# A change to a kernel

A Trainium2 kernel in Tile. Each change is traced through the code before it is run; then its result is given, and at the end why.

## The inputs

From the reference program:

~~~python
D_MODEL = 1024
BATCH = 1
SEQ = 1024
DEPTH = 1
DEC_BATCH = 8
DEC_SEQ = 4
PAST_LEN = 8192
PAGE_SIZE = 128
D_MIX = D_MODEL
D_CONV = D_MIX // 2
CONV_HEADS = 8
D_POOL = D_MIX - D_CONV
POOL_WINDOWS = (2, 4, 8, 16)
N_POOL_GROUPS = len(POOL_WINDOWS)
POOL_GC = D_POOL // N_POOL_GROUPS
POOL_MAX = max(POOL_WINDOWS)
CONV_W = 3
D_IN = 4 * D_CONV + 2 * D_POOL
EPS = 1e-6
kernel_name = "hymba_conv_pool_decoder_step"
_drawn_inputs = setup_inputs
def setup_inputs(seed: int = 0) -> dict:
    key = jax.random.key(seed)
    ks = jax.random.split(key, 12)
    f32 = jnp.float32
    x_prompt = jax.random.normal(ks[0], (BATCH, SEQ, D_MODEL), f32)
    x_sample = jax.random.normal(ks[1], (DEC_BATCH, DEC_SEQ, D_MODEL), f32)
    state_conv = jax.random.normal(ks[2], (DEPTH, DEC_BATCH, CONV_W - 1, D_CONV), f32)
    state_pool = jax.random.normal(ks[3], (DEPTH, DEC_BATCH, POOL_MAX - 1, D_POOL), f32)
    norm_g = 1.0 + 0.02 * jax.random.normal(ks[4], (DEPTH, D_MODEL), f32)
    w_in = jax.random.normal(ks[5], (DEPTH, D_MODEL, D_IN), f32) * D_MODEL ** -0.5
    conv_w = jax.random.normal(ks[6], (DEPTH, CONV_W, D_CONV), f32) * CONV_W ** -0.5
    pool_w = jax.random.normal(ks[7], (DEPTH, N_POOL_GROUPS, POOL_GC, POOL_GC), f32) * POOL_GC ** -0.5
    pool_scale = 1.0 + 0.02 * jax.random.normal(ks[8], (DEPTH, D_POOL), f32)
    w_out = jax.random.normal(ks[9], (DEPTH, D_MIX, D_MODEL), f32) * D_MIX ** -0.5
    final_g = 1.0 + 0.02 * jax.random.normal(ks[10], (D_MODEL,), f32)
    return {"x_prompt": x_prompt, "x_sample": x_sample,
            "state_conv": state_conv, "state_pool": state_pool,
            "norm_g": norm_g, "w_in": w_in, "conv_w": conv_w, "pool_w": pool_w,
            "pool_scale": pool_scale, "w_out": w_out, "final_g": final_g}
def setup_inputs(seed=0):
    import zlib
    import numpy as np
    out = dict(_drawn_inputs(seed))
    spreads = {}
    factors = {}
    for name, (base, spread) in spreads.items():
        noise = np.random.default_rng([zlib.crc32(name.encode()), seed]).standard_normal(out[name].shape)
        drawn = base * np.exp(spread * noise) if base else spread * noise
        out[name] = __import__('jax').numpy.asarray(drawn.astype(out[name].dtype))
    for name, factor in factors.items():
        out[name] = (out[name] * factor).astype(out[name].dtype)
    return out
~~~

## The kernel

This version passes the check below.

~~~python
from contextlib import ExitStack
import concourse.bass as bass
import concourse.tile as tile
from concourse import mybir
from concourse._compat import with_exitstack
F32 = mybir.dt.float32
F32R = mybir.dt.float32r
AF = mybir.ActivationFunctionType
ALU = mybir.AluOpType
ET = mybir.EngineType
P = 128
D = 1024
KD = D // P
KH = KD // 2
SEQ = 1024
NB, NS = 8, 4
NSAMP = NB * NS
TOK = SEQ + NSAMP
NT = 3
TN = TOK // NT
NG = 4
NJ = 4
TAPS = 3
PM = 16
NWARM = 10
EPS = 1e-6
PAIRS = [(("v", 0), ("zb", 0)), (("c", 0), ("u", 0)), (("za", 0), ("b", 0)),
         (("v", 3), ("zb", 3)), (("c", 1), ("u", 1)), (("za", 1), ("b", 1)),
         (("v", 2), ("zb", 2)), (("c", 2), ("u", 2)), (("za", 2), ("b", 2)),
         (("v", 1), ("zb", 1)), (("c", 3), ("u", 3)), (("za", 3), ("b", 3))]
NP = len(PAIRS)
M_ORDER = [t for pair in PAIRS for t in pair]
NF = 2
M_BASE = {"b": 0, "c": 512, "u": 1024, "za": 1536, "v": 2048, "zb": 2560}
E_ORDER = [0, 4, 7, 1, 6, 2, 5, 3]
WF = NF * P + 1
NTT = 5
T0 = NTT * P
TC = TOK - T0
NTOK = (TOK + P - 1) // P
C_CW = 0
C_PS = C_CW + TAPS * NJ
C_CNT = C_PS + NG
C_FG = C_CNT + PM
C_ALL = C_FG + KD
@with_exitstack
def trunk(ctx, tc, xt, xres, xct, w_first, w_in, w_out, pool_w, par, fg, sconv, spool,
          yt, yc_out, nconv_p, npool_p, nconv_s, npool_s):
    nc = tc.nc
    cst = ctx.enter_context(tc.tile_pool(name="cst", bufs=1))
    xp = ctx.enter_context(tc.tile_pool(name="xp", bufs=1))
    wp = ctx.enter_context(tc.tile_pool(name="wp", bufs=1))
    tp = ctx.enter_context(tc.tile_pool(name="tp", bufs=9))
    sp = ctx.enter_context(tc.tile_pool(name="sp", bufs=3))
    sm = ctx.enter_context(tc.tile_pool(name="sm", bufs=2))
    ps = ctx.enter_context(tc.tile_pool(name="ps", bufs=8, space=bass.MemoryType.PSUM))
    cols = [slice(n * TN, (n + 1) * TN) for n in range(NT)]
    both = slice(0, 2 * TN)
    MUL, ADD, SUB = ALU.mult, ALU.add, ALU.subtract
    n0, n1, n2 = cols
    vt = nc.vector.tensor_tensor
    def tmp(name, dtype=F32):
        return tp.tile([P, TOK], dtype, tag="tmp", name=name)
    def snap(name):
        return sp.tile([P, TN], F32, tag="snap", name=name)
    def bank(name):
        return ps.tile([P, 512], F32, tag="ps", name=name)
    def xtile(tag, name):
        return xp.tile([P, 2, KH, TN], F32R, tag=tag, name=name)
    wz = nc.const_aps.tensor(1.0, [P, 512], mybir.dt.bfloat16)
    pw = bank("warm")
    for _ in range(NWARM):
        nc.tensor.matmul(pw, wz[:, 0:P], wz, start=True, stop=True)
    raw = {2: xp.tile([P, KD, TN], F32, tag="xa", name="raw_2"),
           1: xp.tile([P, KD, TN], F32, tag="xc", name="raw_1"),
           0: xp.tile([P, KD, TN], F32, tag="xd", name="raw_0")}
    wfraw = wp.tile([P, KD, WF], F32, tag="wraw", name="wfraw")
    def load_x(n, k, m):
        nc.sync.dma_start(raw[n][:, k:k + m, :], xt[:, n * KD + k:n * KD + k + m, :])
    GROUPS = ((0, 1), (1, 2), (3, 2), (5, 3))
    for k, m in GROUPS:
        nc.sync.dma_start(wfraw[:, k:k + m, :], w_first[:, k:k + m, :])
        for n in (2, 0):
            load_x(n, k, m)
    for k in (0, 4):
        load_x(1, k, 4)
    wraw = {}
    def load_w(p):
        t = wp.tile([P, 4, KH * P], F32, tag="wraw", name=f"wraw_{p}")
        nc.sync.dma_start(t, w_in[:, 2 * p - 2:2 * p].rearrange("p t (h k) c -> p (t h) (k c)", h=2))
        wraw[p] = t
    eps = cst.tile([P, 1], F32, name="eps")
    nc.vector.memset(eps, EPS)
    warm = cst.tile([P, 1], F32, name="warm")
    nc.scalar.activation(warm[:, 0:1], eps, AF.Sqrt)
    ones = tmp("ones")[:, :P]
    nc.vector.memset(ones, 1.0)
    one = cst.tile([P, 1], F32, name="one")
    nc.vector.memset(one, 1.0)
    onesr = cst.tile([P, P], F32R, name="onesr")
    nc.vector.tensor_copy(onesr, ones)
    ident = sm.tile([P, 19 * NB], F32, tag="swin", name="ident")[:, :P]
    nc.gpsimd.memset(ident, 0.0)
    nc.gpsimd.affine_select(out=ident, in_=ident, compare_op=ALU.not_equal, fill=1.0, base=0,
                            pattern=[[-1, P]], channel_multiplier=1)
    ss = cst.tile([P, NTOK], F32, name="ss")
    nc.vector.memset(ss, 1.0)
    part = cst.tile([P, C_ALL], F32, name="part")
    scb = cst.tile([P, NJ, 6 * NB], F32, name="scb")
    spb = cst.tile([P, NG, 19 * NB], F32, name="spb")
    vb = cst.tile([P, PM + TOK], F32, name="vb")
    nc.vector.memset(vb[:, 0:PM], 0.0)
    up = cst.tile([P, 2 + TOK], F32, name="up")
    nc.vector.memset(up[:, 0:2], 0.0)
    ncp = cst.tile([P, NJ, 2], F32, name="ncp")
    npp = cst.tile([P, NG, PM - 1], F32, name="npp")
    R = cst.tile([P, TOK], F32, name="R")
    R2 = cst.tile([P, TOK], F32, name="R2")
    gain = cst.tile([P, KD], F32, name="gain")
    def split2(hi, lo, src):
        nc.scalar.activation(hi, src, AF.Copy)
        nc.vector.tensor_tensor(lo, src, hi.bitcast(F32), op=ALU.subtract)
    def split(dst, src):
        split2(dst[:, 0], dst[:, 1], src)
    A11, A12, A22 = xtile("xe", "A11"), xtile("xf", "A12"), xtile("xg", "A22")
    A21 = xtile("xb", "A21")
    pl = [xtile("xh", "pl_0"), xtile("xi", "pl_1")]
    blocks = {(0, 0): A11, (0, 1): A12, (1, 0): A21, (1, 1): A22, (2, 0): pl[0], (2, 1): pl[1]}
    def split_x(n, k, g):
        dst, src = blocks[n, k // KH], raw[n][:, k]
        hi, lo = (dst[:, a, k % KH] for a in range(2))
        nc.scalar.activation(hi, src, AF.Copy, scale=g)
        nc.vector.scalar_tensor_tensor(lo, src, g, hi.bitcast(F32), op0=MUL, op1=SUB)
    def wtile(i, shape, name, dtype=F32R):
        return wp.tile(shape, dtype, tag=f"wt{i}", name=name)
    w0 = [wtile(h, [P, 2, KH, 2 * P], f"w0_{h}") for h in range(2)]
    def prep_w0(k0, m):
        for h in range(2):
            a, b = max(k0, h * KH), min(k0 + m, (h + 1) * KH)
            if a < b:
                q = slice(a - h * KH, b - h * KH)
                split2(w0[h][:, 0, q], w0[h][:, 1, q], wfraw[:, a:b, :2 * P])
    pm = {}
    def project_first(n, k):
        if k == 0:
            for i in range(2):
                pm[i, n] = bank(f"pm_{i}_{n}")[:, :TN]
        for s, (a, b) in enumerate(((0, 0), (1, 0), (0, 1))):
            for i in range(2):
                nc.tensor.matmul(pm[i, n], w0[k // KH][:, a, k % KH, i * P:(i + 1) * P],
                                 blocks[n, k // KH][:, b, k % KH],
                                 start=k == 0 and s == 0, stop=k == KD - 1 and s == 2)
    unit = {}
    slot = {}
    tw = {}
    def make_t(p, steps=(0, 1)):
        w = wraw[p]
        if 0 in steps:
            tw[p] = wp.tile([P, 4, KH * P], F32, tag="tw", name=f"tw_{p}")
        t = tw[p]
        if 0 in steps:
            vt(t[:, 0:2], w[:, 2:4], w[:, 0::2], op=SUB)
        if 1 in steps:
            vt(t[:, 2], w[:, 3], t[:, 0], op=SUB)
            vt(t[:, 3], w[:, 1], t[:, 2], op=SUB)
    def make_unit(p, u):
        if p not in slot:
            q = slot[p - 1]
            slot[p] = {"a": q["spare"], "d": q["a"], "c": q["c"], "b": q["d"], "spare": q["b"]}
        t = wtile(slot[p][u], [P, 2, 2, KH * P], f"w{u}_{p}")
        src = {"a": wraw, "b": wraw, "c": tw, "d": tw}[u][p][:, 0:2 if u in "ac" else 4][:, -2:]
        split(t, src)
        unit[p, u] = t
    WHERE = {"B21": ("a", 1), "B11": ("a", 0), "B12": ("b", 0), "B22": ("b", 1),
             "T1": ("c", 0), "T3": ("c", 1), "T2": ("d", 0), "T4": ("d", 1)}
    def block(pt, p, w, x, first, last):
        u, i = WHERE[w]
        t = unit[p, u]
        seq = [(k, a, b) for k in range(KH) for a, b in ((0, 1), (1, 0))]
        seq += [(k, 0, 0) for k in range(KH)]
        for s, (k, a, b) in enumerate(seq):
            nc.tensor.matmul(pt, t[:, a, i, k * P:(k + 1) * P], x[:, b, k],
                             start=first and s == 0, stop=last and s == len(seq) - 1,
                             skip_group_check=True)
    def load_rows(t, xk):
        nc.sync.dma_start(xk, xres[t * P:(t + 1) * P])
        return xk
    def square_rows(t, xk):
        nc.scalar.activation(xk, xk, AF.Square, accum_out=ss[:, t:t + 1])
    REST = 2 * TN - T0
    def squares_head(acc):
        sh = tmp("sq_h")[:, :KD * REST].rearrange("p (k c) -> p k c", k=KD)
        nc.scalar.activation(sh, raw[1][:, :, TN - REST:], AF.Square)
        return sh
    def sums_head(acc, sh):
        vt(sh[:, :4], sh[:, :4], sh[:, 4:], op=ADD)
        vt(sh[:, :2], sh[:, :2], sh[:, 2:4], op=ADD)
        vt(acc[:, :REST], sh[:, 0], sh[:, 1], op=ADD)
    def squares_last():
        sq = []
        for k in range(0, KD, 3):
            t = tmp(f"sq_{k}").rearrange("p (k c) -> p k c", c=TN)[:, :min(3, KD - k)]
            nc.scalar.activation(t, raw[2][:, k:min(k + 3, KD)], AF.Square)
            sq.append(t)
        return sq
    def sums_last(acc, sq):
        out = acc[:, REST:TC]
        vt(sq[0], sq[0], sq[1], op=ADD)
        vt(sq[0][:, :2], sq[0][:, :2], sq[2], op=ADD)
        yield
        vt(out, sq[0][:, 0], sq[0][:, 1], op=ADD)
        vt(out, out, sq[0][:, 2], op=ADD)
    def sums_rest(acc):
        pt = bank("rest")
        for t in range(NTT, NTOK):
            m = min(P, TOK - t * P)
            i = t - NTT
            nc.tensor.matmul(pt[:m, i:i + 1], acc[:, i * P:i * P + m], one, start=True, stop=True)
        nc.scalar.copy(ss[:, NTT:NTOK - 1], pt[:, :NTOK - 1 - NTT])
        nc.scalar.copy(ss[:NSAMP, NTOK - 1:], pt[:NSAMP, NTOK - 1 - NTT:NTOK - NTT])
    def rows():
        mru = sm.tile([P, 3, NTOK], F32, tag="mru", bufs=1, name="mru")
        ms, r, u = mru[:, 0], mru[:, 1], mru[:, 2]
        nc.vector.tensor_scalar(ms, ss, 1.0 / D, EPS, op0=ALU.mult, op1=ALU.add)
        nc.scalar.activation(u, ms, AF.Sqrt)
        nc.vector.reciprocal(r, u)
        nc.vector.tensor_tensor(u, ms, r, op=ALU.mult)
        nc.vector.tensor_tensor(u, u, r, op=ALU.mult)
        nc.vector.tensor_scalar(u, u, -0.5, 1.5, op0=ALU.mult, op1=ALU.add)
        nc.vector.tensor_tensor(r, r, u, op=ALU.mult)
        rh = sm.tile([P, NTOK], F32R, tag="rh", bufs=1, name="rh")
        nc.scalar.activation(rh, r, AF.Copy)
        vt(u, r, rh.bitcast(F32), op=ALU.subtract)
        dh, dl = (tp.tile([P, TOK], F32R, tag="tmp", name=f"diag_{a}") for a in range(2))
        for t in range(NTOK):
            m = min(P, TOK - t * P)
            nc.scalar.activation(dh[:, t * P:t * P + m], ident[:, :m], AF.Copy, scale=rh[:, t:t + 1].bitcast(F32))
            nc.vector.tensor_scalar(dl[:, t * P:t * P + m], ident[:, :m], u[:, t:t + 1], None, op0=ALU.mult)
        return dh, dl
    def rows_out(diag):
        for n in range(NT):
            pt = bank(f"pr_{n}")[:, :TN]
            for a in (1, 0):
                nc.tensor.matmul(pt, onesr, diag[a][:, cols[n]], start=a == 1, stop=a == 0)
            nc.scalar.copy(R[:, cols[n]], pt)
        nc.scalar.activation(R2, R, AF.Square)
    def sums_row(sums, name):
        w = sums.shape[1]
        pt = bank(f"pr_{name}")[:, :w]
        two = [tp.tile([P, TOK], F32R, tag="tmp", name=f"two_{a}_{name}")[:, :w] for a in range(2)]
        split2(two[0], two[1], sums)
        for a in (1, 0):
            nc.tensor.matmul(pt, onesr, two[a], start=a == 1, stop=a == 0)
        return pt
    def rows_rsqrt(out, pt, name):
        t = tp.tile([P, 512], F32, tag="tmp", name=f"rt_{name}")[:, :pt.shape[1]]
        nc.scalar.activation(t, pt, AF.Sqrt, scale=1.0 / D, bias=eps[:, 0:1])
        nc.vector.reciprocal(out, t)
        nc.vector.scalar_tensor_tensor(t, pt, D * EPS, out, op0=ALU.add, op1=ALU.mult)
        nc.vector.tensor_tensor(t, t, out, op=ALU.mult)
        nc.vector.tensor_scalar(t, t, -0.5 / D, 1.5, op0=ALU.mult, op1=ALU.add)
        nc.vector.tensor_tensor(out, out, t, op=ALU.mult)
    def silu(z):
        nc.scalar.activation(z, z, AF.Silu)
    done = []
    spill = []
    def finish_mix(m, name):
        done.append(m)
        if len(done) < KD:
            d = tc.dram_tile([P, TOK], F32, name=f"spill_{name}")
            nc.sync.dma_start(d, m)
            spill.append(d)
    pooled = {}
    szb = {}
    pws = cst.tile([P, 2, NG, P], F32R, name="pws")
    def after_v(g):
        w = 2 << g
        nc.scalar.copy(spb[:, g, 15 * NB:], vb[:, PM + SEQ:])
        nc.scalar.copy(npp[:, g, :], vb[:, PM + SEQ - 15:PM + SEQ])
        a, sa = vb, spb[:, g, :]
        bufs = [tmp(f"win_{g}_{z}") for z in range(min(g + 1, 2))]
        sbufs = [sm.tile([P, 19 * NB], F32, tag="swin", name=f"swin_{g}_{z}") for z in range(min(g + 1, 2))]
        st = 0
        for l in range(g + 1):
            s = 1 << l
            lo2 = 2 * s
            o, so = bufs[l % 2], sbufs[l % 2]
            nc.vector.tensor_tensor(o[:, lo2:PM + SEQ], a[:, lo2:PM + SEQ], a[:, lo2 - s:PM + SEQ - s], op=ALU.add)
            st += s
            nc.vector.tensor_tensor(so[:, st * NB:], sa[:, st * NB:], sa[:, (st - s) * NB:(19 - s) * NB], op=ALU.add)
            a, sa = o, so
        pt = tmp(f"pl_{g}")
        nc.vector.scalar_tensor_tensor(pt[:, 0:SEQ], a[:, PM:PM + SEQ], 1.0 / w, vb[:, PM:PM + SEQ],
                                       op0=ALU.mult, op1=ALU.subtract)
        nc.vector.scalar_tensor_tensor(pt[:, SEQ:], sa[:, 15 * NB:], 1.0 / w, spb[:, g, 15 * NB:],
                                       op0=ALU.mult, op1=ALU.subtract)
        e = w - 1
        ft = sm.tile([P, PM], F32, tag="first", bufs=1, name=f"first_{g}")
        nc.vector.tensor_tensor(ft[:, :e], a[:, PM:PM + e], part[:, C_CNT:C_CNT + e], op=ALU.mult)
        nc.vector.tensor_tensor(pt[:, 0:e], ft[:, :e], vb[:, PM:PM + e], op=ALU.subtract)
        two = [tmp(f"pooled_{g}_{a}", F32R) for a in range(2)]
        split2(two[0], two[1], pt)
        pooled[g] = two
    def pool_linear(g):
        m = tmp(f"yb_{g}")
        for n in range(NT):
            pt = bank(f"pp_{g}_{n}")
            for s, (a, b) in enumerate(((0, 1), (1, 0), (0, 0))):
                nc.tensor.matmul(pt[:, :TN], pws[:, a, g, :], pooled[g][b][:, cols[n]],
                                 start=(s == 0), stop=(s == 2))
            nc.vector.scalar_tensor_tensor(m[:, cols[n]], pt[:, :TN], part[:, C_PS + g:C_PS + g + 1],
                                           szb[g][:, cols[n]], op0=ALU.mult, op1=ALU.mult)
        finish_mix(m, f"b_{g}")
    keep = {}
    def after_u(j):
        nc.scalar.copy(scb[:, j, 2 * NB:], up[:, 2 + SEQ:])
        nc.scalar.copy(ncp[:, j, :], up[:, SEQ:SEQ + 2])
        yc = tmp(f"yc_{j}")
        cw = [part[:, C_CW + 4 * t + j:C_CW + 4 * t + j + 1] for t in range(TAPS)]
        nc.scalar.activation(yc[:, :SEQ], up[:, 0:SEQ], AF.Copy, scale=cw[0])
        nc.scalar.activation(yc[:, SEQ:], scb[:, j, 0:NSAMP], AF.Copy, scale=cw[0])
        for t in (1, 2):
            nc.vector.scalar_tensor_tensor(yc[:, :SEQ], up[:, t:t + SEQ], cw[t], yc[:, :SEQ],
                                           op0=ALU.mult, op1=ALU.add)
            nc.vector.scalar_tensor_tensor(yc[:, SEQ:], scb[:, j, t * NB:t * NB + NSAMP], cw[t],
                                           yc[:, SEQ:], op0=ALU.mult, op1=ALU.add)
        vt(yc, yc, R, op=MUL)
        keep["yc"] = yc
    def strassen(p, S1, S2, S3, S4, hooks):
        (q, j), (_, _) = PAIRS[p]
        if q == "v":
            left = vb[:, PM:]
            right = szb[j] = tmp(f"szb_{j}")
            scale = R
        elif q == "c":
            left, right = tmp(f"t_{j}"), tmp(f"um_{j}")
            scale = R2
        else:
            left, right = tmp(f"z_{j}"), tmp(f"y_{j}")
            scale = R
        def plain(i, name):
            pt = bank(name)[:, :TN]
            block(pt, p, ("B11", "B12")[i], pl[0], True, False)
            block(pt, p, ("B21", "B22")[i], pl[1], False, True)
            return pt
        a = bank(f"a_{p}")[:, :TN]
        s1 = snap(f"s1_{p}")
        block(a, p, "B11", A11, True, False)
        nc.scalar.copy(s1, a)
        b = bank(f"b_{p}")[:, :TN]
        block(b, p, "T2", S2, True, False)
        t1 = snap(f"t1_{p}")
        vt(t1, b, s1, op=ADD)
        c = bank(f"c_{p}")[:, :TN]
        block(c, p, "T1", S1, True, False)
        hooks.get("rest", lambda: None)()
        pL = plain(0, f"l_{p}")
        hooks.get("rows", lambda: None)()
        vt(left[:, n2], pL, scale[:, n2], op=MUL)
        block(a, p, "B21", A12, False, True)
        vt(left[:, n0], a, scale[:, n0], op=MUL)
        block(b, p, "T3", S3, False, False)
        t2 = snap(f"t2_{p}")
        vt(t2, b, s1, op=ADD)
        vt(right[:, n1], c, t2, op=ADD)
        hooks["early"]()
        pR = plain(1, f"r_{p}")
        if q == "v":
            vt(right[:, n2], pR, R[:, n2], op=MUL)
        elif q == "c":
            vt(up[:, 2 + 2 * TN:], pR, left[:, n2], op=MUL)
        else:
            nc.scalar.copy(right[:, n2], pR)
        hooks["middle"]()
        block(b, p, "T4", A22, False, True)
        vt(left[:, n1], b, s1, op=ADD)
        vt(left[:, n1], left[:, n1], scale[:, n1], op=MUL)
        block(c, p, "B22", S4, False, True)
        vt(right[:, n0], c, t1, op=ADD)
        hooks["late"]()
        if q == "v":
            after_v(j)
            vt(right[:, both], right[:, both], R[:, both], op=MUL)
            silu(right)
        elif q == "c":
            vt(up[:, 2:2 + 2 * TN], right[:, both], left[:, both], op=MUL)
            after_u(j)
        else:
            silu(left)
            vt(left, left, keep["yc"], op=MUL)
            vt(right, right, left, op=MUL)
            finish_mix(right, f"a_{j}")
    szb[0] = tmp("szb_0")
    heads = [vb[:, PM:], szb[0]]
    with tc.manual_schedule(engines={ET.PE, ET.Activation, ET.DVE, ET.Pool}):
        for k0, m in GROUPS:
            prep_w0(k0, m)
            for k in range(k0, k0 + m):
                for n in (2, 0):
                    split_x(n, k, wfraw[:, k, 2 * P:])
                    project_first(n, k)
        nc.vector.tensor_copy(gain.rearrange("p (k o) -> p k o", o=1), wfraw[:, :, 2 * P:])
        gk = [gain[:, k:k + 1] for k in range(KD)]
        load_w(1)
        nc.sync.dma_start(part, par)
        xk = [load_rows(t, q[:, :D]) for t, q in enumerate((R, R2, up[:, 2:]))]
        slot[1] = {"a": 2, "b": 3, "d": 4, "c": 0}
        slot[2] = {"a": 1, "d": 2, "c": 0, "b": 4, "spare": 3}
        acc = tmp("acc")
        for k in range(KD):
            split_x(1, k, gk[k])
            project_first(1, k)
        sh = squares_head(acc)
        S3f, S2f, S1f = raw[1][:, :KH], raw[1][:, KH:], raw[0][:, :KH]
        vt(S3f, raw[0][:, :KH], raw[1][:, :KH], op=SUB)
        make_unit(1, "a")
        for k in range(KH):
            nc.scalar.activation(S3f[:, k], S3f[:, k], AF.Copy, scale=gk[k])
        for k in range(KH):
            nc.vector.scalar_tensor_tensor(S2f[:, k], S2f[:, k], gk[KH + k], S3f[:, k], op0=MUL, op1=SUB)
        make_t(1)
        make_unit(1, "b")
        for i in range(2):
            nc.scalar.copy(heads[i][:, n2], pm[i, 2])
        sq = squares_last()
        make_unit(1, "d")
        S2 = xtile("xa", "S2")
        split(S2, S2f)
        S3 = xtile("xb", "S3")
        split(S3, S3f)
        make_unit(1, "c")
        x34 = wtile(1, [P, 2, D], "x34", F32)
        xk += [load_rows(t, x34[:, t - 3]) for t in (3, 4)]
        load_w(2)
        for k in range(KH):
            nc.vector.scalar_tensor_tensor(S1f[:, k], S1f[:, k], gk[k], S2f[:, k], op0=MUL, op1=ADD)
        for t in (3, 4, 2):
            square_rows(t, xk[t])
        t_0, um = tmp("t_0"), up[:, 2:]
        def plain1(i):
            pt = bank(f"lr{i}_1")[:, :TN]
            block(pt, 1, ("B11", "B12")[i], pl[0], True, False)
            block(pt, 1, ("B21", "B22")[i], pl[1], False, True)
            return pt
        pL = plain1(0)
        pa, pb, pc = (bank(f"{q}_1")[:, :TN] for q in "abc")
        s1, t1, t2 = (snap(f"{q}_1") for q in ("s1", "t1", "t2"))
        block(pa, 1, "B11", A11, True, False)
        nc.scalar.copy(s1, pa)
        pR = plain1(1)
        block(pa, 1, "B21", A12, False, True)
        S4f = [tp.tile([P, 2, TN], F32, tag="tmp", name=f"S4f_{h}") for h in range(2)]
        for k in range(KH):
            nc.vector.scalar_tensor_tensor(S4f[k // 2][:, k % 2], raw[0][:, KH + k], gk[KH + k], S2f[:, k],
                                           op0=MUL, op1=SUB)
        S1 = xtile("xc", "S1")
        split(S1, S1f)
        make_unit(2, "a")
        for n in (0, 1):
            for i in range(2):
                nc.scalar.copy(heads[i][:, cols[n]], pm[i, n])
        block(pb, 1, "T2", S2, True, False)
        vt(t1, pb, s1, op=ADD)
        S4 = xtile("xd", "S4")
        for h in range(2):
            ks = slice(2 * h, 2 * h + 2)
            split2(S4[:, 0, ks], S4[:, 1, ks], S4f[h])
        block(pc, 1, "T1", S1, True, False)
        nc.scalar.copy(t_0[:, n2], pL)
        make_t(2, (0,))
        nc.scalar.copy(t_0[:, n0], pa)
        block(pb, 1, "T3", S3, False, False)
        vt(t2, pb, s1, op=ADD)
        vt(um[:, n1], pc, t2, op=ADD)
        make_t(2, (1,))
        make_unit(2, "d")
        for t in range(2):
            square_rows(t, xk[t])
        block(pb, 1, "T4", A22, False, True)
        vt(t_0[:, n1], pb, s1, op=ADD)
        make_unit(2, "c")
        block(pc, 1, "B22", S4, False, True)
        vt(um[:, n0], pc, t1, op=ADD)
        for _ in sums_last(acc, sq):
            pass
        sums_head(acc, sh)
        make_unit(2, "b")
        vt(up[:, 2 + 2 * TN:], pR, t_0[:, n2], op=MUL)
        vt(up[:, 2:2 + 2 * TN], um[:, both], t_0[:, both], op=MUL)
    diag = []
    nc.sync.dma_start(scb[:, :, 0:2 * NB], sconv)
    nc.sync.dma_start(spb[:, :, 0:15 * NB], spool)
    def scale_heads():
        vt(up[:, 2:], up[:, 2:], R2, op=MUL)
        after_u(0)
        vt(vb[:, PM:], vb[:, PM:], R, op=MUL)
        vt(szb[0], szb[0], R, op=MUL)
        silu(szb[0])
        pwraw = tmp("pwraw")[:, :NG * P].rearrange("p (g c) -> p g c", c=P)
        nc.sync.dma_start(pwraw, pool_w)
        split(pws, pwraw)
        after_v(0)
    def rest():
        sums_rest(acc)
        diag.extend(rows())
    def rows_2():
        rows_out(diag)
    def pair(p):
        nxt = p + 1 < NP
        def early():
            if nxt:
                load_w(p + 1)
                make_t(p + 1)
                make_unit(p + 1, "a")
        def middle():
            if nxt:
                make_unit(p + 1, "d")
                make_unit(p + 1, "c")
        def late():
            if nxt:
                make_unit(p + 1, "b")
            if p == 2:
                scale_heads()
        hooks = {"early": early, "middle": middle, "late": late}
        if p == 2:
            hooks.update(rest=rest, rows=rows_2)
        strassen(p, S1, S2, S3, S4, hooks)
        if p == 3:
            pool_linear(0)
        if PAIRS[p - 1][0][0] == "v":
            pool_linear(PAIRS[p - 1][0][1])
    with tc.manual_schedule(engines={ET.PE}):
        for p in range(2, NP):
            pair(p)
    nc.sync.dma_start(npool_p, npp)
    nc.sync.dma_start(npool_s, spb[:, :, 4 * NB:])
    nc.sync.dma_start(nconv_p, ncp)
    nc.sync.dma_start(nconv_s, scb[:, :, 4 * NB:])
    wo, mix = {}, {}
    fgt = vb[:, :D]
    nc.sync.dma_start(fgt, fg.partition_broadcast(P))
    WO_TAG = [(wp, "wraw"), (wp, "tw")]
    WO_TAG += [(wp, f"wt{slot[NP - 1][u]}") for u in ("spare", "a", "c", "d", "b")] + [(xp, "xd")]
    MIX_TAG = ["xe", "xc", "xa", "xf", "xb", "xh", "xi", "xg"]
    for k in range(KD):
        pool, tag = WO_TAG[k]
        wr = tp.tile([P, D], F32, tag="tmp", name=f"woraw_{k}")
        nc.sync.dma_start(wr, w_out[:, k])
        wo[k] = pool.tile([P, 2, D], F32R, tag=tag, name=f"wo_{k}")
        split(wo[k], wr)
        if k < KD - 1:
            mr = tmp(f"mixraw_{k}")
            nc.sync.dma_start(mr, spill[k])
        else:
            mr = done[k]
        mix[k] = xp.tile([P, 2, TOK], F32R, tag=MIX_TAG[k], name=f"mix_{k}")
        split(mix[k], mr)
    PASSES = ((1, 0), (0, 1), (0, 0))
    zt = {}
    def load_zt(t):
        zt[t] = tp.tile([P, D], F32, tag="tmp", name=f"zt_{t}")
        nc.sync.dma_start(zt[t], xres[t * P:(t + 1) * P])
    def pieces(t):
        cut = (0, 512, 768, 1024) if t == NTT - 1 else (0, 512, 1024)
        return [(slice(a, b), bank(f"po_{t}_{a}")[:, :b - a]) for a, b in zip(cut, cut[1:])]
    def out_mm(c, pt, t, k):
        for s, (a, b) in enumerate(PASSES):
            nc.tensor.matmul(pt, mix[k][:, b, t * P:(t + 1) * P], wo[k][:, a, c],
                             start=(k == 0 and s == 0), stop=(k == KD - 1 and s == 2))
    def out_tail(t, pcs):
        z = zt[t]
        last = t == NTT - 1
        ss = sm.tile([P, 3], F32, tag="ss", name=f"ss_{t}")
        for i, (c, pt) in enumerate(pcs):
            nc.vector.tensor_tensor(z[:, c], pt, z[:, c], op=ALU.add)
            nc.scalar.activation(pt, z[:, c], AF.Square, accum_out=ss[:, i:i + 1])
        rest = sm.tile([P, 2], F32, tag="rest", name=f"rest_{t}")
        if len(pcs) == 3:
            nc.vector.tensor_tensor(rest[:, 1:2], ss[:, 0:1], ss[:, 1:2], op=ALU.add)
        head = rest[:, 1:2] if len(pcs) == 3 else ss[:, 0:1]
        nc.vector.tensor_scalar(rest[:, 0:1], head, 1.0 / D, EPS, op0=ALU.mult, op1=ALU.add)
        nc.vector.tensor_scalar(rest[:, 1:2], rest[:, 0:1], -0.5, None, op0=ALU.mult)
        if last:
            for c, _ in pcs[:-1]:
                nc.vector.tensor_tensor(z[:, c], z[:, c], fgt[:, c], op=ALU.mult)
            G, H = 384, pcs[-1][0].start
            zg = tp.tile([P, D - H], F32, tag="tmp", name="zg")
            nc.gpsimd.tensor_tensor(zg, z[:, H:], fgt[:, H:], op=ALU.mult)
        i = len(pcs) - 1
        four = sm.tile([P, 4], F32, tag="four", name=f"four_{t}")
        s1, h, r, u = (four[:, q:q + 1] for q in range(4))
        nc.scalar.activation(s1, ss[:, i:i + 1], AF.Sqrt, scale=1.0 / D, bias=rest[:, 0:1])
        nc.vector.scalar_tensor_tensor(h, ss[:, i:i + 1], -0.5 / D, rest[:, 1:2], op0=ALU.mult, op1=ALU.add)
        nc.vector.reciprocal(r, s1)
        nc.vector.tensor_scalar(u, r, r[:, 0:1], h[:, 0:1], op0=ALU.mult, op1=ALU.mult)
        nc.vector.scalar_tensor_tensor(r, u, 1.5, r, op0=ALU.add, op1=ALU.mult)
        rows = slice(t * P, (t + 1) * P)
        if last:
            nc.vector.tensor_scalar(z[:, :G], z[:, :G], r[:, 0:1], None, op0=ALU.mult)
            nc.scalar.activation(z[:, G:H], z[:, G:H], AF.Copy, scale=r[:, 0:1])
            nc.vector.tensor_scalar(z[:, H:], zg, r[:, 0:1], None, op0=ALU.mult)
            nc.sync.dma_start(yt[rows, :G], z[:, :G])
            nc.scalar.dma_start(yt[rows, G:], z[:, G:])
        else:
            nc.vector.scalar_tensor_tensor(z, z, r[:, 0:1], fgt, op0=ALU.mult, op1=ALU.mult)
            nc.sync.dma_start(yt[rows], z)
    zc = {}
    def load_zc(d):
        t = tp.tile([P, 2, TC], F32, tag="tmp", name=f"zc_{d}")
        nc.sync.dma_start(t, xct[:, d:d + 2, :])
        for q in range(2):
            zc[d + q] = t[:, q, :]
        zc[d, 2] = t
    first = [0, 1, 2]
    for t in first:
        load_zt(t)
    pcs = {t: pieces(t) for t in first}
    for k in range(KD):
        for t in first:
            for c, pt in pcs[t]:
                out_mm(c, pt, t, k)
    for t in first:
        out_tail(t, pcs[t])
    for d in range(0, KD, 2):
        load_zc(d)
    accc = R2[:, :TC]
    for d in range(KD):
        pt = bank(f"pc_{d}")[:, :TC]
        for k in range(KD):
            for s, (a, b) in enumerate(PASSES):
                nc.tensor.matmul(pt, wo[k][:, a, d * P:(d + 1) * P], mix[k][:, b, T0:],
                                 start=(k == 0 and s == 0), stop=(k == KD - 1 and s == 2))
        nc.vector.tensor_tensor(zc[d], pt, zc[d], op=ALU.add)
        if d == 0:
            nc.scalar.activation(accc, zc[d], AF.Square)
        else:
            nc.scalar.activation(pt, zc[d], AF.Square)
            nc.vector.tensor_tensor(accc, pt, accc, op=ALU.add)
    def chan_tail():
        rc = R[:, :TC]
        rows_rsqrt(rc, sums_row(accc, "c"), "c")
        for d0, m in ((0, 2), (2, 2), (4, 2), (6, 2)):
            for d in range(d0, d0 + m):
                nc.vector.scalar_tensor_tensor(zc[d], zc[d], part[:, C_FG + d:C_FG + d + 1], rc,
                                               op0=ALU.mult, op1=ALU.mult)
            nc.sync.dma_start(yc_out[:, d0:d0 + m, :], zc[d0, m])
    for t in range(len(first), NTT):
        load_zt(t)
    for t in range(len(first), NTT):
        p2 = pieces(t)
        for i, (c, pt) in enumerate(p2):
            for k in range(KD):
                out_mm(c, pt, t, k)
            if t == len(first) and i == 0:
                chan_tail()
        out_tail(t, p2)
_INS = [
    ("xt", (P, NT * KD, TN)), ("xres", (T0, D)), ("xct", (P, KD, TC)), ("w_first", (P, KD, WF)),
    ("w_in", (P, len(M_ORDER) - NF, KD, P)),
    ("w_out", (P, KD, D)), ("pool_w", (P, NG, P)), ("par", (P, C_ALL)), ("fg", (D,)),
    ("sconv", (P, NJ, 2 * NB)), ("spool", (P, NG, 15 * NB)),
]
_OUTS = [
    ("yt", (T0, D)), ("yc", (P, KD, TC)), ("nconv_p", (P, NJ, 2)), ("npool_p", (P, NG, PM - 1)),
    ("nconv_s", (P, NJ, 2 * NB)), ("npool_s", (P, NG, 15 * NB)),
]
def _lay_out(x_prompt, x_sample, state_conv, state_pool, norm_g, w_in, conv_w, pool_w,
             pool_scale, w_out, final_g):
    import numpy as np
    f = lambda a: np.asarray(a, dtype=np.float32)
    x = np.concatenate([f(x_prompt)[0], f(x_sample).transpose(1, 0, 2).reshape(NSAMP, D)], axis=0)
    xt = x.reshape(NT, TN, KD, P).transpose(3, 0, 2, 1).reshape(P, NT * KD, TN)
    xct = x[T0:].reshape(TC, KD, P).transpose(2, 1, 0)
    w = f(w_in)[0]
    wi = np.stack([
        w[:, M_BASE[q] + i * P:M_BASE[q] + (i + 1) * P].reshape(KD, P, P).transpose(1, 0, 2)
        for q, i in M_ORDER], axis=1)
    wf = np.concatenate([wi[:, :NF].transpose(0, 2, 1, 3).reshape(P, KD, NF * P),
                         f(norm_g)[0].reshape(KD, P).T[:, :, None]], axis=2)
    wo = f(w_out)[0].reshape(KD, P, D)[E_ORDER].transpose(1, 0, 2)
    par = np.concatenate([
        f(conv_w)[0].reshape(TAPS * NJ, P).T,
        f(pool_scale)[0].reshape(NG, P).T,
        np.broadcast_to((1.0 / np.arange(1, PM + 1)).astype(np.float32), (P, PM)),
        f(final_g).reshape(KD, P).T,
    ], axis=1)
    sc = f(state_conv)[0].reshape(NB, 2, NJ, P).transpose(3, 2, 1, 0).reshape(P, NJ, 2 * NB)
    sp = f(state_pool)[0].reshape(NB, 15, NG, P).transpose(3, 2, 1, 0).reshape(P, NG, 15 * NB)
    arrays = dict(xt=xt, xres=x[:T0], xct=xct, w_first=wf, w_in=wi[:, NF:], w_out=wo,
                  pool_w=f(pool_w)[0].transpose(1, 0, 2), par=par, fg=f(final_g), sconv=sc, spool=sp)
    return {f"in_{n}_dram": np.ascontiguousarray(arrays[n]) for n, _ in _INS}
def _give_back(r):
    import numpy as np
    yt, yc, ncp, npp, ncs, nps = (np.asarray(r[f"out_{n}_dram"]) for n, _ in _OUTS)
    c = np.ascontiguousarray
    y = np.concatenate([yt, yc.transpose(2, 1, 0).reshape(TC, D)], axis=0)
    return (
        c(y[:SEQ].reshape(1, SEQ, D)),
        c(y[SEQ:].reshape(NS, NB, D).transpose(1, 0, 2)),
        c(ncp.transpose(2, 1, 0).reshape(1, 1, 2, NJ * P)),
        c(npp.transpose(2, 1, 0).reshape(1, 1, 15, NG * P)),
        c(ncs.reshape(P, NJ, 2, NB).transpose(3, 2, 1, 0).reshape(1, NB, 2, NJ * P)),
        c(nps.reshape(P, NG, 15, NB).transpose(3, 2, 1, 0).reshape(1, NB, 15, NG * P)),
    )
def kernel(**inputs):
    import concourse.bacc as _bacc
    from concourse.bass_utils import run_bass_kernel_spmd as _run
    arrays = _lay_out(**inputs)
    nc = _bacc.Bacc("TRN2", target_bir_lowering=False, num_devices=1, dynamic_dma_scratch_size=1024)
    args = [nc.dram_tensor(f"in_{n}_dram", s, F32, kind="ExternalInput").ap() for n, s in _INS]
    args += [nc.dram_tensor(f"out_{n}_dram", s, F32, kind="ExternalOutput").ap() for n, s in _OUTS]
    with tile.TileContext(nc) as tc:
        trunk(tc, *args)
    r = _run(nc, [arrays], core_ids=[0])
    return _give_back(r.results[0])
~~~

## The check

Each version is built for the chip and then run in the instruction-level simulator with its race detector on. The run must end, and the outputs must be finite and agree with the reference within bounds. A version can fail by a data race, a semaphore race, a deadlock, NaN or inf, wrong values, a read of memory that it has not written, or a refusal by the build. The simulator fills memory that was never written with NaN and refuses most reads of bytes that still belong to an earlier tile. Tile gives a tile its slot at its first write; tiles of one tag take their slots in the order in which the code first writes them, while other ready work may be reordered; a deadlock over slots is found when the kernel is built.

## Change 1, to the kernel above

~~~diff
--- before.py
+++ after.py
@@ -77,7 +77,7 @@
     wfraw = wp.tile([P, KD, WF], F32, tag="wraw", name="wfraw")
     def load_x(n, k, m):
         nc.sync.dma_start(raw[n][:, k:k + m, :], xt[:, n * KD + k:n * KD + k + m, :])
-    GROUPS = ((0, 1), (1, 2), (3, 2), (5, 3))
+    GROUPS = ((0, 1), (1, 1), (2, 1), (3, 2), (5, 3))
     for k, m in GROUPS:
         nc.sync.dma_start(wfraw[:, k:k + m, :], w_first[:, k:k + m, :])
         for n in (2, 0):
@@ -326,6 +326,13 @@
                                            yc[:, SEQ:], op0=ALU.mult, op1=ALU.add)
         vt(yc, yc, R, op=MUL)
         keep["yc"] = yc
+    begun = {}
+    def first_a(p):
+        a = bank(f"a_{p}")[:, :TN]
+        s1 = snap(f"s1_{p}")
+        block(a, p, "B11", A11, True, False)
+        nc.scalar.copy(s1, a)
+        begun[p] = a, s1
     def strassen(p, S1, S2, S3, S4, hooks):
         (q, j), (_, _) = PAIRS[p]
         if q == "v":
@@ -338,33 +345,40 @@
         else:
             left, right = tmp(f"z_{j}"), tmp(f"y_{j}")
             scale = R
-        def plain(i, name):
+        def plain(i, name, hook=None):
             pt = bank(name)[:, :TN]
             block(pt, p, ("B11", "B12")[i], pl[0], True, False)
+            if hook:
+                hook()
             block(pt, p, ("B21", "B22")[i], pl[1], False, True)
             return pt
-        a = bank(f"a_{p}")[:, :TN]
-        s1 = snap(f"s1_{p}")
-        block(a, p, "B11", A11, True, False)
-        nc.scalar.copy(s1, a)
+        if p not in begun:
+            first_a(p)
+        a, s1 = begun[p]
         b = bank(f"b_{p}")[:, :TN]
         block(b, p, "T2", S2, True, False)
         t1 = snap(f"t1_{p}")
         vt(t1, b, s1, op=ADD)
         c = bank(f"c_{p}")[:, :TN]
         block(c, p, "T1", S1, True, False)
+        pL = plain(0, f"l_{p}")
         hooks.get("rest", lambda: None)()
-        pL = plain(0, f"l_{p}")
-        hooks.get("rows", lambda: None)()
-        vt(left[:, n2], pL, scale[:, n2], op=MUL)
+        def scaled():
+            vt(left[:, n2], pL, scale[:, n2], op=MUL)
+            vt(left[:, n0], a, scale[:, n0], op=MUL)
+        if "rows" not in hooks:
+            vt(left[:, n2], pL, scale[:, n2], op=MUL)
         block(a, p, "B21", A12, False, True)
-        vt(left[:, n0], a, scale[:, n0], op=MUL)
+        if "rows" not in hooks:
+            vt(left[:, n0], a, scale[:, n0], op=MUL)
         block(b, p, "T3", S3, False, False)
         t2 = snap(f"t2_{p}")
         vt(t2, b, s1, op=ADD)
         vt(right[:, n1], c, t2, op=ADD)
         hooks["early"]()
-        pR = plain(1, f"r_{p}")
+        pR = plain(1, f"r_{p}", hooks.get("rows"))
+        if "rows" in hooks:
+            scaled()
         if q == "v":
             vt(right[:, n2], pR, R[:, n2], op=MUL)
         elif q == "c":
@@ -420,8 +434,9 @@
             nc.vector.scalar_tensor_tensor(S2f[:, k], S2f[:, k], gk[KH + k], S3f[:, k], op0=MUL, op1=SUB)
         make_t(1)
         make_unit(1, "b")
-        for i in range(2):
-            nc.scalar.copy(heads[i][:, n2], pm[i, 2])
+        for n in (2, 0):
+            for i in range(2):
+                nc.scalar.copy(heads[i][:, cols[n]], pm[i, n])
         sq = squares_last()
         make_unit(1, "d")
         S2 = xtile("xa", "S2")
@@ -429,13 +444,10 @@
         S3 = xtile("xb", "S3")
         split(S3, S3f)
         make_unit(1, "c")
-        x34 = wtile(1, [P, 2, D], "x34", F32)
-        xk += [load_rows(t, x34[:, t - 3]) for t in (3, 4)]
         load_w(2)
+        make_unit(2, "a")
         for k in range(KH):
             nc.vector.scalar_tensor_tensor(S1f[:, k], S1f[:, k], gk[k], S2f[:, k], op0=MUL, op1=ADD)
-        for t in (3, 4, 2):
-            square_rows(t, xk[t])
         t_0, um = tmp("t_0"), up[:, 2:]
         def plain1(i):
             pt = bank(f"lr{i}_1")[:, :TN]
@@ -444,37 +456,38 @@
             return pt
         pL = plain1(0)
         pa, pb, pc = (bank(f"{q}_1")[:, :TN] for q in "abc")
-        s1, t1, t2 = (snap(f"{q}_1") for q in ("s1", "t1", "t2"))
+        s1, t1, t2 = t_0[:, n1], um[:, n0], um[:, n1]
         block(pa, 1, "B11", A11, True, False)
         nc.scalar.copy(s1, pa)
+        for t in (2, 0, 1):
+            square_rows(t, xk[t])
+        xk += [load_rows(t, xk[t - 3]) for t in (3, 4)]
         pR = plain1(1)
         block(pa, 1, "B21", A12, False, True)
+        block(pb, 1, "T2", S2, True, False)
+        vt(t1, pb, s1, op=ADD)
         S4f = [tp.tile([P, 2, TN], F32, tag="tmp", name=f"S4f_{h}") for h in range(2)]
         for k in range(KH):
             nc.vector.scalar_tensor_tensor(S4f[k // 2][:, k % 2], raw[0][:, KH + k], gk[KH + k], S2f[:, k],
                                            op0=MUL, op1=SUB)
         S1 = xtile("xc", "S1")
         split(S1, S1f)
-        make_unit(2, "a")
-        for n in (0, 1):
-            for i in range(2):
-                nc.scalar.copy(heads[i][:, cols[n]], pm[i, n])
-        block(pb, 1, "T2", S2, True, False)
-        vt(t1, pb, s1, op=ADD)
+        for i in range(2):
+            nc.scalar.copy(heads[i][:, n1], pm[i, 1])
         S4 = xtile("xd", "S4")
         for h in range(2):
             ks = slice(2 * h, 2 * h + 2)
             split2(S4[:, 0, ks], S4[:, 1, ks], S4f[h])
-        block(pc, 1, "T1", S1, True, False)
+        first_a(2)
         nc.scalar.copy(t_0[:, n2], pL)
-        make_t(2, (0,))
+        make_t(2)
         nc.scalar.copy(t_0[:, n0], pa)
         block(pb, 1, "T3", S3, False, False)
         vt(t2, pb, s1, op=ADD)
+        make_unit(2, "d")
+        block(pc, 1, "T1", S1, True, False)
         vt(um[:, n1], pc, t2, op=ADD)
-        make_t(2, (1,))
-        make_unit(2, "d")
-        for t in range(2):
+        for t in (3, 4):
             square_rows(t, xk[t])
         block(pb, 1, "T4", A22, False, True)
         vt(t_0[:, n1], pb, s1, op=ADD)
~~~

### Trace

1. Hunks in order.
- GROUPS: the (1,2) group becomes (1,1),(2,1). It touches the DMAs into `wfraw` (tag wraw) and `raw`, and `prep_w0`.
- `first_a`/`begun`: new helper writing bank `a_p` and a snap tile.
- `strassen`: `plain` takes a hook. `rest` moves behind `pL`. `rows` moves inside `plain(1)`. For the pair with `rows`, the two scalings of `left` go into `scaled()`.
- Heads: the `pm[i, 0]` copies move up beside `pm[i, 2]`.
- `x34` is removed from wt1, and `make_unit(2, "a")` moves up to right after `load_w(2)`.
- Pair 1: `s1, t1, t2` become slices of `t_0` and `um` instead of snaps. Rows 3 and 4 load into `xk[0]`, `xk[1]` (R, R2). T2 comes earlier, T1 later, and `first_a(2)` is inserted. `make_t(2)` is whole, `make_unit(2, "d")` precedes T1, and the squares of rows 3 and 4 come late.

2. GROUPS. The ranges 0, 1, 2, 3-4, 5-7 cover k=0..7 once. In `prep_w0(3,2)`, h=0 gets q=3:4 and h=1 gets q=0:1. For (1,1) and (2,1) only h=0 fires. Every `wfraw[:, k, 2*P:]` read sits in a loaded row. Closed.

3. Do the `pm` banks and the new order of first writes fit 8 banks? The order is warm, six `pm`, lr0_1 (8 in all), a_1, lr1_1, b_1, a_2, c_1.
- a_1 takes warm's bank, whose matmuls finished long before.
- lr1_1 and b_1 need two `pm` banks. The copies for n=2 and n=0 are emitted before `squares_last()`, so four are free.
- At c_1 the live ones are at most lr0, a_1, lr1, b_1, a_2, c_1 and two `pm[i,1]`, which is 8. The `pm[i,1]` copies precede `first_a(2)` on ACT and need only matmuls already past on PE.

No cycle.

4. The weight slots. `make_unit(2,"a")` goes to wt1, whose holder is now w0_1, last read by `project_first(1, 7)`, earlier on PE. Its source `wraw[2]` is written by `load_w(2)`, which waits for the readers of wraw_1: `make_unit(1,"a")`, `make_t(1)` and `make_unit(1,"b")`, all emitted earlier.
- `make_unit(2,"d")` takes wt2, held by unit (1,"a"). Its readers B11 and B21 in both `plain1(0)` and `pa` are all earlier in PE order.
- "c" takes wt0 from unit (1,"c"), read by T3 and by the moved T1. Both precede `make_unit(2, "c")`, which remains after T4.
- "b" takes wt4 from (1,"d"), after T4.
- `make_t(2)` takes tw after units (1,"c") and (1,"d") have read tw_1.

Closed.

5. Do `s1 = t_0[:, n1]`, `t1 = um[:, n0]`, `t2 = um[:, n1]` overwrite something live? `um` is `up[:, 2:]`, and `xk[2]` is its first 1024 columns, squared in place by `square_rows(2)`. In the new code `for t in (2, 0, 1): square_rows(t, xk[t])` stands before `vt(t1, pb, s1, op=ADD)`. The tracked overlap makes DVE wait for ACT, and `ss[:, 2]` has by then been taken.

Order of values:
- s1 = B11·A11. t1 = T2+s1 goes into um n0.
- t2 = T2+T3+s1 goes into um n1.
- `vt(um[:, n1], pc, t2)` runs in place, with pc holding only T1 as before.
- `vt(t_0[:, n1], pb, s1)` is in place after the last other reader of s1.
- `vt(um[:, n0], pc, t1)` is in place after B22.

The copies `t_0[:, n2]` and `t_0[:, n0]` are disjoint from n1. Each in-place add has equal input and output addresses, one PSUM input and one SBUF input, legal on VectorE. All 1056 columns of `t_0` are written before the products. The partial reads of pb and pc fall between the same blocks. Closed.

6. Rows 3 and 4. `xk += [load_rows(t, xk[t - 3]) for t in (3, 4)]` evaluates the list with xk of length 3, giving xk[0] and xk[1], that is R[:, :1024] and R2[:, :1024]. Squares 0 and 1 are emitted before, so the DMA waits for them. `square_rows(3)` and `(4)` follow on ACT and wait for the DMA.

Can the sync queue be stuck? Ahead of these are `part`, rows 0-2 and `load_w(2)`, none waiting on a later ACT operation. R and R2 are next written in `rows_out`, which comes after `rows()` has read `ss`. Closed.

7. PE, ACT and DVE in program order. PE runs lr0, a_1, lr1, B21, T2, a_2, T3, T1, T4, B22. T2 needs S2, split earlier. a_2 needs unit (2,"a"), emitted earlier. T1 needs S1 in xc: raw_1's readers (S2 and S3 splits, S1f, S4f) are before it. S1's DVE half stands after `vt(t1)`, which needs T2, earlier on PE, and the copy of s1 and `square_rows(2)`, both earlier on ACT. The split of S4 needs xd, with raw_0's readers before it. T4 waits for `vt(t2)`, which needs T3. No backward edge.

8. The tag tmp, 9 slots. In order: ones, sq_h, szb_0, three sq, t_0 (now earlier, at s1), S4f_0, S4f_1, acc. After ones is released the rest are exactly 9, so no further release is required. Pair 2 then writes dh, dl, y_0, z_0. `right[:, n1]` is now first-written before `left`, a swap. By then t_0, sq, sq_h and S4f have no reader left. The live ones are szb_0, dh, dl, y_0, z_0, which is five. The tiles of `scale_heads` come afterwards as before: szb_0, y_0, z_0, yc_0, pwraw, win_0_0, pl_0 and the two pooled are nine, with dh and dl already released by `rows_out`. Closed.

9. Snaps. s1_2, t1_2 and t2_2 fill three slots, then pair 3 follows as these are released.

10. Pair 2 banks with `rows` inside `plain(1)`. Live are a_2, b_2, c_2, l_2, r_2, which is five, and `rows_out` wants three more. The bank of `rest` is released by two ACT copies that depend on nothing later, as are c_1 and lr1_1 by DVE products. Five plus three is eight, so pr_0..pr_2 fit. Next, pr matmuls need dh and dl, which derive from `ss` and `ident`, not from the held PSUM. The ACT copies into R free pr_0..pr_2, and `scaled()` then frees l and a, so pair 3 finds banks. No deadlock.

11. Does the hook between two halves of r_2's group break accumulation? The Trainium skill's PSUM page states that a `first_mm` clears its own 2 KiB bank in the quadrants written. pr banks are other banks, so r_2's bits remain and its B22 adds. The same holds for `first_a(2)` between T2 and T3: a_2 is not pb's bank, and a_2's later B21 finds its bits set.

12. Values in pair 2. `PAIRS[2]` is za/b, so scale is R, written by `rows_out` before `scaled()` is emitted. The n1 scaling in `vt(left[:, n1], left[:, n1], scale[:, n1])` comes later still. `a` in `scaled()` is read after its B21, and nothing else writes it. left n0, n1 and n2 are all written before `silu(left)`. For other pairs `"rows" not in hooks` keeps the old statements, and `hooks.get("rows")` is None. `begun[p]` is filled by `first_a(p)` for p≥3 with the same order of bank and snap.

13. Weighing. The riskiest new accesses are t1 and t2 in `um` over row 2, closed by `square_rows(2)` standing before `vt(t1, ...)`, and the eight full banks in `rows_out`, closed by the independent release of `rest`. Nothing found fails. The forecast is a pass, with remaining doubt on slot scheduling in the pair loop.

Verdict before the run: it passes the check (chance of passing: 88 in 100).

### Result

The version passed the check. It also gave the right result on a Trainium2 chip.

## Why change 1 passed

A near version deadlocked:

~~~text
DeadlockException: Deadlock detected!
Tile wraw_3_753 (needed by I-754, InstDMACopy from kernel.py::90) is waiting for a slot of tag 'wraw' of pool 'wp' (bufs=1); all of that tag's slots are held by wraw_2_410.
Tile t2_1_450 (needed by I-568, InstTensorTensor from kernel.py::486) is waiting for a slot of tag 'snap' of pool 'sp' (bufs=3); all of that tag's slots are held by s1_1_448, s1_2_536, t1_1_449.
Tile wb_2_623 (needed by I-624, InstActivation from kernel.py::121) is waiting for a slot of tag 'wt4' of pool 'wp' (bufs=1); all of that tag's slots are held by wd_1_398.
If the tiles on a line above must be live at the same time, raise bufs= for their tag or give some of them another tag.
[cut]
~~~

From that version to this one:

~~~diff
--- before.py
+++ after.py
@@ -457,5 +457,5 @@
         pL = plain1(0)
         pa, pb, pc = (bank(f"{q}_1")[:, :TN] for q in "abc")
-        s1, t1, t2 = (snap(f"{q}_1") for q in ("s1", "t1", "t2"))
+        s1, t1, t2 = t_0[:, n1], um[:, n0], um[:, n1]
         block(pa, 1, "B11", A11, True, False)
         nc.scalar.copy(s1, pa)
~~~

The easiest place to break was the `snap` tag. Its pool is `tc.tile_pool(name="sp", bufs=3)`, and `first_a(2)` now writes `s1_2` in the middle of pair 1.

The line that keeps this right is `s1, t1, t2 = t_0[:, n1], um[:, n0], um[:, n1]`. With it pair 1 takes no snap, and `s1_2` is the only one live there.

The near version kept three snaps for pair 1. First writes then run `s1_1`, `t1_1`, `s1_2`, `t2_1`. None of the first three can be released before `t2_1`:
- `s1_1` is read by `vt(t2, pb, s1, op=ADD)` itself and again after T4.
- `t1_1` is read after B22.
- `s1_2` is read in pair 2.

The message names exactly these three as holders and `t2_1` as the waiter. Its other lines likely follow: T4 cannot add to `pb` before `t2` has read it, so `wd_1` keeps `wt4` from `wb_2`, and `wraw_2`, which `wb_2` reads, keeps `wraw_3` out.

The slices are sound because `square_rows` of row 2 stands before `t1`, and each slice is overwritten only by its own last reader.

The rule, from the code and the message: a fourth live tile of a three-slot tag cannot be placed.

The trace in hindsight. Step 9 decided the slot question with "s1_2, t1_2 and t2_2 fill three slots", and step 5 showed the replacement slices safe. Step 9 did not say that `first_a(2)` would make a fourth live snap if pair 1 kept its three, and step 13 ranked `um` and the banks as riskiest instead.

One detail of step 10 is false: `c_1` is not released by a product, since its last reader is the add `vt(um[:, n0], pc, t1, op=ADD)`; only `lr1_1` is released by a product. The conclusion of that step is not affected.

The pass settles, for this build, the doubt left in step 13 on slot scheduling in the pair loop. The correct chip result is separate evidence that the in-place slices give right values.

To carry over. When a later round's first product is moved into an earlier round, count the live tiles of each tag that both rounds write, in first-write order, and check that some holder can be released before the next first write.
